# A change to a kernel

A Trainium2 kernel in raw Bass. Each change is traced through the code before it is run; then its result is given, and at the end why.

## The inputs

From the reference program:

~~~python
D_MODEL = 1024
BATCH = 1
SEQ = 512
DEPTH = 1
CHUNK = 64
EPS = 1e-6
FFN_DIM = 2816
GLA_HEADS = 4
GLA_DK = D_MODEL // 2
GLA_DV = D_MODEL
GLA_HK = GLA_DK // GLA_HEADS
GLA_HV = GLA_DV // GLA_HEADS
GLA_GK_RANK = 16
GLA_GATE_NORM = 16.0
SSM_D_INNER = 2 * D_MODEL
SSM_HEADDIM = 64
SSM_HEADS = SSM_D_INNER // SSM_HEADDIM
SSM_GROUPS = 8
SSM_HPG = SSM_HEADS // SSM_GROUPS
SSM_DSTATE = 128
SSM_CONV = 4
SSM_CONV_DIM = SSM_D_INNER + 2 * SSM_GROUPS * SSM_DSTATE
ATT_HEADS = 16
ATT_HD = D_MODEL // ATT_HEADS
ATT_W = ATT_HEADS * ATT_HD
ATT_LEFT_CHUNKS = 8
ATT_MAX_REL = 256
N_BRANCH = 3
IN_SIZES = (GLA_DK, GLA_DK, GLA_DV, GLA_DV, GLA_GK_RANK, SSM_D_INNER, SSM_CONV_DIM, SSM_HEADS, ATT_W, ATT_W, ATT_W, N_BRANCH * D_MODEL)
N_IN = sum(IN_SIZES)
kernel_name = 'hybrid_gla_ssd_chunkattn_macaron'
F32 = jnp.float32
~~~

The reference program's inputs, by name, type and shape:

~~~text
x: float32 [1, 512, 1024]
ffn1_norm: float32 [1, 1024]
ffn1_w_gate: float32 [1, 1024, 2816]
ffn1_w_up: float32 [1, 1024, 2816]
ffn1_w_down: float32 [1, 2816, 1024]
mix_norm: float32 [1, 1024]
w_in: float32 [1, 1024, 15408]
gla_w_gk: float32 [1, 16, 512]
gla_b_gk: float32 [1, 512]
gla_norm: float32 [1, 256]
ssm_conv_w: float32 [1, 4, 4096]
ssm_conv_b: float32 [1, 4096]
ssm_dt_bias: float32 [1, 32]
ssm_A_log: float32 [1, 32]
ssm_D: float32 [1, 32]
ssm_norm: float32 [1, 2048]
attn_rel_bias: float32 [1, 513, 16]
gate_bias: float32 [1, 3072]
w_branch_gla: float32 [1, 1024, 1024]
w_branch_ssm: float32 [1, 2048, 1024]
w_branch_attn: float32 [1, 1024, 1024]
w_out: float32 [1, 1024, 1024]
ffn2_norm: float32 [1, 1024]
ffn2_w_gate: float32 [1, 1024, 2816]
ffn2_w_up: float32 [1, 1024, 2816]
ffn2_w_down: float32 [1, 2816, 1024]
final_norm: float32 [1024]
~~~

## The kernel

This version passes the check below. Parts that the changes do not touch are left out, as marked.

~~~python
from contextlib import ExitStack
import numpy as np
import concourse.bass as bass
from concourse import mybir
F32 = mybir.dt.float32
F32R = mybir.dt.float32r
ALU = mybir.AluOpType
ACT = mybir.ActivationFunctionType
P = 128
T = 512
D = 1024
KT = D // P
FFN = 2816
FT = FFN // P
TT = T // P
CH = 64
NCH = T // CH
HG = 4
NG = 8
HPG = 4
# ... lines 21 to 33 left out
N_SMALL = N_DOWN1 + 3 * KT
N_SSM = N_SMALL + 1
# ... lines 36 to 75 left out
ROUND = {
    "scalar": {
        "conv_begun": 4, "conv_tanh": 4, "x_copied": 1, "b_copied": 1, "decay_exp": 1, "z_tanh": 2,
        "ssm_squares": 4, "ssm_scaled_act": 2, "ssm_hi": 2,
        "gla_exp": 1, "gla_kt_copied": 1, "gla_r_tanh": 2, "gla_squares": 4, "gla_hi": 2,
        "att_qk_hi": 4, "att_p": 4, "att_pt_a": 4, "att_hi": 2,
# ... lines 82 to 93 stand in the diff
        "gla_a_done": 1, "gla_kt_turned": 1, "gla_u_done": 2, "gla_o_done": 1, "gla_turned": 1,
        "att_s": 2, "att_s_mid": 2, "att_turned": 4, "att_pv": 2,
    },
}
PER = {name: k for sems in ROUND.values() for name, k in sems.items()}
def after(name, r, j=0):
    return PER[name] * (r + 1) + j + 1
def last(name, r):
    return PER[name] * (r + 1) + PER[name] if not isinstance(r, int) or r >= 0 else PER[name]
def build(nc, a, out):
    ctx = ExitStack()
    with ctx:
        def sb(name, shape, dt=F32, stack=None):
            return (stack or ctx).enter_context(nc.sbuf_tensor(name, shape, dt))
        h = sb("h", [P, KT, T])
        r = ExitStack()
        UH = sb("UH", [P, KT, T], F32R, r)
        UL = sb("UL", [P, KT, T], F32R, r)
        r.close()
        r = ExitStack()
        GH = sb("GH", [P, KT, T], F32R, r)
# ... lines 115 to 126 stand in the diff
        WH01 = sb("WH01", [P, 2 * SLAB + TM_LATER], F32R)
        causal = sb("causal", [P, CH])
        half_gate_bias = sb("half_gate_bias", [P, 3 * KT])
# ... lines 130 to 136 left out
        ggrp = sb("ggrp", [P, 8])
# ... lines 138 to 155 left out
        gsc = sb("gsc", [P, 24, HPG])
# ... lines 157 to 167 left out
        early.close()
# ... lines 169 to 171 left out
        r = ExitStack()
# ... lines 173 to 175 left out
        HL = sb("HL", [P, FT, T], F32R, r)
        hid = sb("hid", [P, RING, T], F32, r)
        r.close()
# ... lines 179 to 191 stand in the diff
        BT = sb("BT", [P, T], F32, w)
        CT = sb("CT", [P, T], F32, w)
        CV = sb("CV", [P, 2, T], F32, w)
        TH = sb("TH", [P, 2, T], F32, w)
        ZS = sb("ZS", [P, TT, 256], F32, w)
        prep = ExitStack()
        dtv = sb("dtv", [P, T], F32, prep)
        dtw = sb("dtw", [P, 6, P], F32, prep)
        prep.close()
        XDT = sb("XDT", [P, TT, 256], F32, w)
        XTE = sb("XTE", [P, TT, 256], F32, w)
        prep = ExitStack()
        un = sb("un", [P, KT, T], F32, prep)
        prep.close()
        XD = sb("XD", [P, TT, 256], F32, w)
# ... lines 207 to 214 left out
        Y = sb("Y", [P, TT, 256], F32, w)
# ... lines 216 to 262 left out
        G = ctx.enter_context(nc.psum_tensor("G", [P, 3, T], F32))
        I01 = ctx.enter_context(nc.psum_tensor("I01", [P, 2 * T], F32))
        I2 = ctx.enter_context(nc.psum_tensor("I2", [P, T], F32))
        I34 = ctx.enter_context(nc.psum_tensor("I34", [P, 2 * T], F32))
        kept_rows = nc.dram_tensor("kept_rows", (2, TT * HS, CH), F32, kind="Internal").ap()
        sems = {}
        def sem(name):
            sems[name] = ctx.enter_context(nc.semaphore(name))
            return sems[name]
        slab_landed = [sem(f"slab_landed{s}") for s in range(RING)]
        split_hi, split_lo, slab_done = sem("split_hi"), sem("split_lo"), sem("slab_done")
        g_free = [sem(f"g_free{s}") for s in range(3)]
        gate_scaled, gate_ready, gate_rms, hid_ready, hh_ready, hl_ready = (
            sem("gate_scaled"), sem("gate_ready"), sem("gate_rms"), sem("hid_ready"), sem("hh_ready"), sem("hl_ready"))
        h_updated, squared, acc_updated = sem("h_updated"), sem("squared"), sem("acc_updated")
        acc_clear = sem("acc_clear")
        norm_sums, norm_var, norm_rstd, norm_bc = (
            sem("norm_sums"), sem("norm_var"), sem("norm_rstd"), sem("norm_bc"))
        ut_ready, uh_ready, ul_ready = sem("ut_ready"), sem("uh_ready"), sem("ul_ready")
        rms_ready, raw_taps, z_scaled, z_gated = (
            sem("rms_ready"), sem("raw_taps"), sem("z_scaled"), sem("z_gated"))
        x_landed = [sem(f"x_landed{m}") for m in range(KT)]
        first_landed, first_hi, first_lo, second_hi = (
            sem("first_landed"), sem("first_hi"), sem("first_lo"), sem("second_hi"))
# ... lines 287 to 293 stand in the diff
        dt_act, dt_dve, dt_pe = sem("dt_act"), sem("dt_dve"), sem("dt_pe")
        rows_turned, rows_copied, rows_kept, rows_landed, decay_bounded = (
            sem("rows_turned"), sem("rows_copied"), sem("rows_kept"), sem("rows_landed"), sem("decay_bounded"))
        gk_act, gk_dve, gk_pe, gk_pool = sem("gk_act"), sem("gk_dve"), sem("gk_pe"), sem("gk_pool")
        bias_landed = [sem(f"bias_landed{s}") for s in range(2)]
        bias_masked = sem("bias_masked")
        taps = sem("taps")
        for group in ROUND.values():
            for name in group:
                sem(name)
        def inc(ins, name):
            return ins.then_inc(sems[name], 1)
# ... lines 306 to 330 left out
        def _(sp):
# ... lines 332 to 336 left out
            sp.dma_start(cst[:, 0:C_CONV], a["cst"][:, 0:C_CONV]).then_inc(cst_landed, 16)
            cut = FIRST_PIECE * P
            sp.dma_start(RAW[:, 0, 0:cut], slabs[0, :, 0:cut]).then_inc(first_landed, 16)
            sp.dma_start(RAW[:, 0, cut:SLAB], slabs[0, :, cut:SLAB]).then_inc(slab_landed[0], 16)
            for m in range(X_BY_ACT, KT):
                sp.dma_start(h[:, m, :], a["x"][:, m, :]).then_inc(x_landed[m], 16)
            load(At(1))
            sp.wait_ge(x_landed[KT - 1], 16)
            load(At(2))
            sp.dma_start(cst[:, C_CONV:], a["cst"][:, C_CONV:]).then_inc(cst_rest, 16)
            sp.wait_ge(consts, N_CONSTS)
            for k in range(3):
                sp.dma_start(wgk_raw[32 * k:32 * k + 16, :], a["wgk"]).then_inc(wgk_landed, 16)
            def next_load(n):
                sp.wait_ge(split_lo, n.value - (RING - 1))
                load(n)
            def move_x(g):
# ... lines 354 to 361 stand in the diff
                    next_load(At(n))
                with sp.Fori(whole, end // RING) as i:
                    for j in range(RING):
                        next_load(At(j, i, RING))
                for n in range(end // RING * RING, end):
# ... lines 367 to 391 stand in the diff
                sp.dma_start(out[:, m:m + 2, HALVES[0]], h[:, m:m + 2, HALVES[0]]).then_inc(stored, 16)
            for m in range(1, KT, 2):
                sp.wait_ge(out_ready, KT + m + 1)
                sp.dma_start(out[:, m, HALVES[1]], h[:, m, HALVES[1]]).then_inc(stored, 16)
        @block.gpsimd
        def _(pool):
# ... lines 398 to 423 left out
                cols = slice(2 * half_no, 2 * half_no + 2)
                nc.gpsimd.tensor_tensor(rstd4[:, cols], var4[:, cols], minus_half[:, cols], ALU.pow).then_inc(norm_rstd, 1)
# ... lines 426 to 431 stand in the diff
                pool.wait_ge(sems["ssm_scaled_act"], last("ssm_scaled_act", g - 1))
                inc(nc.gpsimd.tensor_tensor(var4[:, 0:TT], ss4[:], four_eps[:], ALU.add), "ssm_var")
                pool.wait_ge(sems["ssm_var"], after("ssm_var", g))
                inc(nc.gpsimd.tensor_tensor(rstd4[:, 0:TT], var4[:, 0:TT], minus_half[:, 0:TT], ALU.pow), "ssm_rstd")
            def gla(hd):
                pool.wait_ge(sems["gla_var"], after("gla_var", hd))
                inc(nc.gpsimd.tensor_tensor(rstd4[:, 0:TT], var4[:, 0:TT], minus_half[:, 0:TT], ALU.pow), "gla_rstd")
            def ffn(f):
# ... lines 440 to 443 left out
                with pool.Fori(0, FT // 3) as i:
# ... lines 445 to 450 left out
            nc.gpsimd.tensor_tensor(WGK[32:64, :], wgk_raw[32:64, :], WGK[32:64, :].bitcast(F32),
                                    ALU.subtract).then_inc(wgk_split, 1)
# ... lines 453 to 462 stand in the diff
            for hd in range(HG - 1):
                gla(hd)
# ... lines 465 to 474 left out
        def _(pe):
# ... lines 476 to 542 left out
            def tm_tile(n, wn, j, thirds=range(3), source=(NH, NL)):
                if j == 0 and thirds[0] == 0:
                    need_hi(n)
                dst = G[:, (wn + j // 2).slot, (j % 2) * 256:(j % 2 + 1) * 256]
# ... lines 547 to 593 left out
            def last_half(half_no, steps):
                n0 = N_DOWN2 + 3 * (KT - 1)
                dst = (I01[:, T:T + 256], I34[:, 0:256])[half_no]
# ... lines 597 to 610 left out
            def ffn(f):
# ... lines 612 to 648 left out
                def down(m, t, c, n):
# ... lines 650 to 653 left out
                    blocks(I01[:, t * T:(t + 1) * T], n, *DOWN_K[c], HH, HL, c == 0, c == 2).then_inc(slab_done, 1)
# ... lines 655 to 687 left out
            def ssm_turn(g):
                pe.wait_ge(sems["conv_done"], last("conv_done", g))
                pe.wait_ge(sems["ssm_y"], last("ssm_y", g - 1))
# ... lines 691 to 699 left out
            def ssm_cb_u(g):
# ... lines 701 to 705 left out
                pe.wait_ge(sems["xte_ready"], after("xte_ready", g))
                pe.wait_ge(sems["xdt_ready"], after("xdt_ready", g))
# ... lines 708 to 712 left out
                pe.wait_ge(sems["ssm_y"], after("ssm_y", g - 1, 0))
# ... lines 714 to 724 left out
            def ssm_inter(g):
                pe.wait_ge(sems["ssm_chain"], last("ssm_chain", g))
                for c in range(NCH):
                    if c == NCH - 2:
                        pe.wait_ge(sems["m_ready"], after("m_ready", g))
# ... lines 730 to 811 left out
            pe.wait_ge(sems["ssm_lo"], last("ssm_lo", 3))
# ... lines 813 to 819 left out
            need_slab(n + 4)
            pe.wait_ge(sems["ssm_lo"], last("ssm_lo", NG - 2))
            output_part(n + 4, wn + 1, KT, 2 * KT - 2, SH, SL, False, False)
# ... lines 823 to 829 stand in the diff
                dst = (I01[:, 0:T], I01[:, T:], I34[:, 0:T], I34[:, T:])[hd]
                ins = mm(dst, WGK[:, hd * P:(hd + 1) * P], LR[:], start=True, stop=True)
            ins.then_inc(gk_pe, 1)
            output_part(n + 4, wn + 1, 2 * KT - 2, 2 * KT, SH, SL, False, True, KT - 2)
            output_part(n + 5, wn + 3, 2 * KT - 2, 2 * KT, SH, SL, False, True, KT - 2)
            with pe.Fori(0, 2) as i:
# ... lines 836 to 989 left out
        def _(act):
# ... lines 991 to 997 left out
            A = nc.scalar.activation
# ... lines 999 to 1005 left out
            def raw_hi(m, stage):
# ... lines 1007 to 1011 left out
                A(UH[:, bass.ds(m, 1), :].rearrange("p a t -> p (a t)"), h[:, bass.ds(m, 1), :].rearrange("p a t -> p (a t)"),
                  ACT.Copy, scale=cst[:, bass.ds((C_N1, C_NM, C_N2)[k] + m, 1)]).then_inc(uh_ready, 1)
            def square(m, k, slot, wait=True):
# ... lines 1015 to 1019 left out
                A(sq[:, slot, :], h[:, bass.ds(m, 1), :].rearrange("p a t -> p (a t)"), ACT.Square).then_inc(squared, 1)
# ... lines 1021 to 1025 left out
            def ffn(f):
# ... lines 1027 to 1029 left out
                def tile(ft, n, t, weights=True):
# ... lines 1031 to 1033 left out
                    A(hid[:, t, :], hid[:, t, :], ACT.Silu).then_inc(gate_ready, 1)
# ... lines 1035 to 1050 left out
                def down(m, n, t):
# ... lines 1052 to 1061 left out
                    if f and isinstance(m, int) and m == KT - 1:
                        act.wait_ge(acc_updated, 8 * 3 + m + 1)
                        for half_no in range(2):
                            act.wait_ge(h_updated, RES0 + 16 + KT + half_no)
                            cols = HALVES[half_no]
                            A(sq[:, t, cols], h[:, m, cols], ACT.Square).then_inc(squared, 1)
# ... lines 1068 to 1074 left out
            def dt_exp():
                act.wait_ge(cst_rest, 16)
                act.wait_ge(dt_dve, DT_ABS)
                A(dtw[:, 2, :], dtw[:, 1, :], ACT.Exp, scale=-1.0).then_inc(dt_act, 1)
                A(minus_a[:], cst[:, C_ALOG:C_ALOG + HS], ACT.Exp).then_inc(dt_act, 1)
# ... lines 1080 to 1091 left out
            def decays_bound(g):
                act.wait_ge(sems["seg_ready"], after("seg_ready", g))
                A(M[:], M[:], ACT.Relu, scale=-1.0).then_inc(decay_bounded, 1)
# ... lines 1095 to 1097 left out
            def decay_exps():
                act.wait_ge(dt_pe, 2)
                flat = SC[:].rearrange("p r h -> p (r h)")
                nc.scalar.copy(flat[:, 24 * HS:28 * HS], I34[:, 0:128]).then_inc(dt_act, 1)
                A(flat[:, 12 * HS:16 * HS], I34[:, 0:128], ACT.Exp).then_inc(dt_act, 1)
                A(flat[:, 8 * HS:12 * HS], I34[:, 128:256], ACT.Exp).then_inc(dt_act, 1)
                for odd, src in enumerate((I34[:, 256:384], I34[:, T:T + 128])):
                    A(SC[:, 16 + odd:24:2, :], src.rearrange("p (c h) -> p c h", h=HS), ACT.Exp).then_inc(dt_act, 1)
            def conv_begin(p, t, n, wn, weights=True):
# ... lines 1107 to 1112 left out
                act.wait_ge(sems["conv_done"], after("conv_done", p, t - 2))
# ... lines 1114 to 1133 left out
            def z_tanh(p, n, wn):
                act.wait_ge(slab_done, n.value + 2)
                act.wait_ge(sems["conv_done"], last("conv_done", p))
                for s in range(2):
                    inc(A(TH[:, s, :], G[:, (wn + s).slot, :], ACT.Tanh, scale=0.5), "z_tanh")
                hi(n + 3)
            def ssm_copy_exp(g, n=None):
# ... lines 1141 to 1155 stand in the diff
                act.wait_ge(sems["u_done"], last("u_done", g - 1))
                inc(nc.scalar.copy(BK[:].rearrange("p j c -> p (j c)"), I2[:]), "b_copied")
                if n is not None:
                    hi(n)
            def squares(src, dump, dst, name, g, scale=1.0):
                for j in range(TT):
                    act.wait_ge(sems[name], after(name, g, j - 1))
                    inc(A(dump[:], src(j), ACT.Square, scale=scale, accum_out=dst[:, j:j + 1]), name)
            def ssm_squares(g):
                act.wait_ge(sems["ssm_y"], last("ssm_y", g))
                act.wait_ge(sems["ssm_chain"], last("ssm_chain", g))
                squares(lambda j: Y[:, j, :], ssm_dump, ss4, "ssm_squares", g, 1.0 / 16)
            def ssm_scale(g):
                act.wait_ge(sems["ssm_rstd"], last("ssm_rstd", g))
# ... lines 1170 to 1176 left out
            ssm_norm_cols = [ggrp[:, f:f + 1] for f in range(2)]
            gla_norm_cols = [cst[:, C_GN + f:C_GN + f + 1] for f in range(2)]
            def gate_tanh(wn, slot, n, col):
                act.wait_ge(slab_done, n.value + 1)
                A(gate_th[:, slot, :], G[:, wn.slot, :], ACT.Tanh, bias=half_gate_bias[:, bass.ds(col, 1)],
                  scale=0.5).then_inc(g_free[wn.slot], 1)
# ... lines 1183 to 1212 left out
            def ssm_first():
# ... lines 1214 to 1230 left out
                raw_z(n + 4, wn + 4)
                conv_begin(1, 0, n + 6, wn + 6, False)
                ssm_copy_exp(0, n + 8)
                for s in range(2):
                    act.wait_ge(z_scaled, 2 * s + 2)
                    inc(A(Y[:, 2 * s:2 * s + 2, :], ZS[:, 2 * s:2 * s + 2, :], ACT.Tanh, scale=0.5), "z_tanh")
            def ssm_hi(g):
# ... lines 1238 to 1245 stand in the diff
                act.wait_ge(sems["ssm_turned"], last("ssm_turned", 0))
                for f in range(2):
                    inc(A(SH[:, 2 * NG - 2 + f, :], I34[:, f * T:(f + 1) * T], ACT.Copy, scale=ssm_norm_cols[f]), "ssm_hi")
            def ssm_round(p, n, wn, inner, not_last=True):
                first = isinstance(p, int) and p == 1
                for t in range(4):
                    if first and t == 0:
# ... lines 1253 to 1255 left out
                    if t == 0 and not first:
                        ssm_copy_exp(inner, n + 3)
                    if first and t == 1:
# ... lines 1259 to 1267 stand in the diff
                decays_bound(p)
                if not_last:
                    rows_load(p + 1)
# ... lines 1271 to 1274 left out
            ssm_round(1, At(N_SSM + 6), At(W_SSM + 6), 0)
            with act.Fori(0, NG - 3) as i:
                ssm_round(i + 2, At(N_SSM + 12, i, 6), At(W_SSM + 12, i, 6), i + 1)
            ssm_round(NG - 1, At(N_SSM + 6 * (NG - 1)), At(W_SSM + 6 * (NG - 1)), NG - 2, False)
            g = NG - 1
            n, wn = At(N_MERGE1), At(W_MERGE1)
            gate_tanh(wn, 0, n, KT)
            hi(n + 3)
# ... lines 1283 to 1290 stand in the diff
            for s in (6, 7, 8):
                hi(n + s)
            act.preload_act_table_set("natural_log_exp_and_others")
            for hd in range(HG):
                act.wait_ge(gk_dve, 2 * (hd + 1))
                A(EX[:, hd, :], EX[:, hd, :], ACT.Exp, scale=-1.0).then_inc(gk_act, 1)
                act.wait_ge(gk_act, 2 * hd + 1)
                A(EX[:, hd, :], EX[:, hd, :], ACT.Ln, bias=1.0).then_inc(gk_act, 1)
# ... lines 1299 to 1316 left out
            def gla_proj(p, n, wn, inner):
# ... lines 1318 to 1321 left out
                if inner is not None:
                    act.wait_ge(sems["gla_kt_turned"], after("gla_kt_turned", inner))
# ... lines 1324 to 1401 left out
            def merge2_part(nt, kind, n, wn, ahead=True):
# ... lines 1403 to 1406 left out
                if kind == 3:
                    act.wait_ge(m_final, nt + 1)
                    A(MH[:, bass.ds(nt, 1), :].rearrange("p a t -> p (a t)"),
                      merged[:, bass.ds(nt, 1), :].rearrange("p a t -> p (a t)"), ACT.Copy,
                      scale=0.5).then_inc(mh_ready, 1)
# ... lines 1412 to 1454 left out
        def _(dve):
# ... lines 1456 to 1462 left out
            def tile_of(ap, k):
                return ap[:, bass.ds(k, 1), :].rearrange("p a t -> p (a t)")
            def lo(n):
# ... lines 1466 to 1468 left out
                V.tensor_tensor(slab(WL, n), RAW[:, n.slot, :], slab(WH, n).bitcast(F32),
                                ALU.subtract).then_inc(split_lo, 1)
# ... lines 1471 to 1477 left out
            def raw_lo(m, stage):
                dve.wait_ge(uh_ready, 8 * stage + m + 1)
                col = (C_N1, C_NM, None, C_N2)[stage]
                V.scalar_tensor_tensor(tile_of(UL, m), tile_of(h, m), cst[:, bass.ds(col + m, 1)],
                                       tile_of(UH, m).bitcast(F32), ALU.mult, ALU.subtract).then_inc(ul_ready, 1)
# ... lines 1483 to 1485 left out
            def take_rms(k):
                dve.wait_ge(norm_bc, k + 1)
                V.tensor_copy(rms[:], I34[:, 0:T]).then_inc(rms_ready, 1)
# ... lines 1489 to 1512 left out
            def ffn(f):
                n0, nd = (N_FFN1, N_DOWN1) if f == 0 else (N_FFN2, N_DOWN2)
                def tile(ft, n, t):
                    first = isinstance(ft, int) and ft == 0
# ... lines 1517 to 1535 left out
                    V.tensor_tensor(tile_of(HL, ft), hid[:, t, :], tile_of(HH, ft).bitcast(F32),
                                    ALU.subtract).then_inc(hl_ready, 1)
# ... lines 1538 to 1615 left out
            def norm_mixer():
# ... lines 1617 to 1619 left out
                def scaled_lo(m):
                    dve.wait_ge(uh_ready, 16 + m + 1)
                    V.tensor_tensor(NL[:, m, :], un[:, m, :], NH[:, m, :].bitcast(F32),
                                    ALU.subtract).then_inc(ul_ready, 1)
# ... lines 1624 to 1653 left out
                V.tensor_tensor(LR[64:LR_ROWS, :], dtv[64:LR_ROWS, :], LR[64:LR_ROWS, :].bitcast(F32),
                                ALU.subtract).then_inc(lr_ready, 1)
# ... lines 1656 to 1661 left out
            def group_scalars(g):
                inc(V.tensor_copy(gsc[:], SC[:, 0:24, bass.ds(HPG * g, HPG)]), "group_const")
                dve.wait_ge(sems["group_const"], after("group_const", g))
            def decay_logs(g):
                dve.wait_ge(rows_landed, 32 * (g + 1))
                dve.wait_ge(sems["intra_done"], last("intra_done", g - 1))
                inc(V.tensor_tensor(M[:], cum_rows[:].rearrange("p (j r t) -> p j r t", j=TT, t=CH),
                                    bc(SC[:, 24:28, bass.ds(HPG * g, HPG)], CH), ALU.subtract), "seg_ready")
            def group_norm(g):
                dve.wait_ge(sems["x_copied"], last("x_copied", g - 1))
                inc(V.tensor_copy(ggrp[:, 2:6], cst[:, bass.ds(C_GRP + 6 * g + 2, 4)]), "group_norm")
            def group_gain(g):
# ... lines 1674 to 1696 stand in the diff
            def conv_taps(p, t, n, wn, taps_back=(1, 2, 3)):
                raw = isinstance(p, int) and p == 0
                cv, src = CV[:, t % 2, :], raw_x(t) if raw else G[:, wn.slot, :]
# ... lines 1700 to 1710 left out
            def conv_silu(p, t):
# ... lines 1712 to 1717 left out
                dst = (XT[:, 0, :], XT[:, 1, :], BT[:], CT[:])[t]
                inc(V.scalar_tensor_tensor(dst, TH[:, t % 2, :], 1.0, CV[:, t % 2, :], ALU.add, ALU.mult), "conv_done")
# ... lines 1720 to 1724 left out
                                           ALU.mult).then_inc(g_free[(wn + s).slot], 1)
            def rows(k):
                return bc(gsc[:, 4 * k:4 * k + 4, :].rearrange("p j r -> p (j r)"), CH)
# ... lines 1728 to 1752 stand in the diff
                inc(V.tensor_tensor(CBM[:], I2[:, 0:256].rearrange("p (j t) -> p j t", t=CH),
                                    causal[:].unsqueeze(1).to_broadcast([P, TT, CH]), ALU.mult), "cb_masked")
            def ssm_m(g):
                dve.wait_ge(sems["cb_masked"], after("cb_masked", g))
                dve.wait_ge(sems["decay_exp"], after("decay_exp", g))
                inc(V.tensor_tensor(M[:], M[:], CBM[:].unsqueeze(2).to_broadcast([P, TT, HPG, CH]), ALU.mult),
                    "m_ready")
            def ssm_chain(g):
# ... lines 1761 to 1763 left out
                for c in range(7):
# ... lines 1765 to 1767 left out
                        inc(V.tensor_copy(SS[:, 1, :], u), "ssm_chain")
                        k += 1
                    else:
                        dve.wait_ge(sems["ssm_chain"], after("ssm_chain", g, k - 1))
# ... lines 1772 to 1774 left out
                        dve.wait_ge(sems["ssm_chain"], after("ssm_chain", g, k - 1))
                        inc(V.tensor_tensor(SS[:, c + 1, :], ST[:], u, ALU.add), "ssm_chain")
                        k += 1
                assert k == PER["ssm_chain"]
            def ssm_y(g):
                dve.wait_ge(sems["inter_done"], after("inter_done", g))
                if not isinstance(g, int) or g > 0:
                    dve.wait_ge(y_blocks, g)
                yf = Y[:].rearrange("p j c -> p (j c)")
                inc(V.tensor_tensor(heads(yf), heads(I34[:]), rows(3), ALU.mult), "ssm_y")
                dve.wait_ge(sems["ssm_y"], after("ssm_y", g, 0))
                dve.wait_ge(sems["intra_done"], after("intra_done", g))
                inc(V.tensor_tensor(yf, yf, I01[:], ALU.add), "ssm_y")
                dve.wait_ge(sems["ssm_y"], after("ssm_y", g, 1))
                dve.wait_ge(sems["x_copied"], after("x_copied", g))
                inc(V.tensor_tensor(yf, yf, XD[:].rearrange("p j c -> p (j c)"), ALU.add), "ssm_y")
                dve.wait_ge(sems["ssm_y"], after("ssm_y", g, 2))
                inc(V.tensor_tensor(yf, yf, ZS[:].rearrange("p j c -> p (j c)"), ALU.mult), "ssm_y")
            def ssm_scale(g):
                dve.wait_ge(sems["ssm_rstd"], last("ssm_rstd", g))
                for j in range(TT // 2, TT):
                    inc(V.tensor_scalar(Y[:, j, :], Y[:, j, :], rstd4[:, j:j + 1], None, ALU.mult), "ssm_scaled")
            def evict_lo(src, dH, dL, k0, scale, hi_name, g, name):
                for f in range(2):
                    dve.wait_ge(sems[hi_name], after(hi_name, g, f))
                    inc(V.scalar_tensor_tensor(tile_of(dL, k0 + f), src[:, f * T:(f + 1) * T], scale[f],
                                               tile_of(dH, k0 + f).bitcast(F32), ALU.mult, ALU.subtract), name)
            def take_output(wn, gate_wn, n, slot, nt):
                dve.wait_ge(g_free[gate_wn.slot], gate_wn.read)
                dve.wait_ge(slab_done, n.value + 1)
                dst = gate_th[:, slot, :] if nt is None else tile_of(merged, nt)
                V.scalar_tensor_tensor(dst, gate_th[:, slot, :], 1.0, G[:, wn.slot, :],
                                       ALU.add, ALU.mult).then_inc(g_free[wn.slot], 1)
            def merge2_part(nt, kind, n, wn, gate_wn):
# ... lines 1809 to 1815 left out
                if kind == 3:
                    dve.wait_ge(mh_ready, nt + 1)
                    V.scalar_tensor_tensor(tile_of(ML, nt), tile_of(merged, nt), 0.5, tile_of(MH, nt).bitcast(F32),
                                           ALU.mult, ALU.subtract).then_inc(ml_ready, 1)
# ... lines 1820 to 1830 left out
            V.tensor_tensor(slab(WL, At(0))[:, 0:cut], RAW[:, 0, 0:cut], slab(WH, At(0))[:, 0:cut].bitcast(F32),
                            ALU.subtract).then_inc(first_lo, 1)
            raw_lo(1, 0)
            dve.wait_ge(split_hi, 1)
            V.tensor_tensor(slab(WL, At(0))[:, cut:SLAB], RAW[:, 0, cut:SLAB], slab(WH, At(0))[:, cut:SLAB].bitcast(F32),
                            ALU.subtract).then_inc(split_lo, 1)
# ... lines 1837 to 1864 left out
            def first_z():
                for s in range(2):
                    z = ZS[:, 2 * s:2 * s + 2, :]
                    dve.wait_ge(sems["z_tanh"], after("z_tanh", 0, s))
                    V.scalar_tensor_tensor(z, Y[:, 2 * s:2 * s + 2, :], 1.0, z, ALU.add, ALU.mult).then_inc(z_gated, 1)
                dve.wait_ge(z_gated, 2)
            def ssm_round(p, n, wn, inner):
                first = isinstance(p, int)
# ... lines 1873 to 1875 left out
                for t in range(4):
                    if t == 2 and first:
                        lo(n + 5)
                    if t == 1 and first:
                        ssm_cb(inner)
                        ssm_chain(inner)
                    if t or not first:
                        conv_taps(p, t, n + t, wn + t)
                    if t == 1 and first:
                        ssm_m(inner)
                    if t == 0 and not first:
# ... lines 1887 to 1894 stand in the diff
                        ssm_m(inner)
                    if t == 2 and first:
# ... lines 1897 to 1902 stand in the diff
                        ssm_y(inner)
                if first:
                    ssm_scale(inner)
                decay_logs(p)
                if not first:
                    ssm_scale(inner)
                turn_y(inner)
                z_silu(p, wn + 4)
                lo(n + 7)
# ... lines 1912 to 1918 stand in the diff
            ssm_first()
            ssm_round(1, At(N_SSM + 6), At(W_SSM + 6), 0)
            with dve.Fori(0, NG - 2) as i:
                taps_n[0] = 0
                taps_base[0] = 8 * i + 16
                ssm_round(i + 2, At(N_SSM + 12, i, 6), At(W_SSM + 12, i, 6), i + 1)
            g = NG - 1
# ... lines 1926 to 1929 left out
            ssm_cb(g)
            ssm_chain(g)
            ssm_m(g)
# ... lines 1933 to 1939 stand in the diff
            lo(n + 6)
            take_output(wn + 1, wn, n + 4, 0, 0)
            lo(n + 7)
# ... lines 1943 to 1945 left out
            for hd in range(HG):
                src = (I01[:, 0:T], I01[:, T:], I34[:, 0:T], I34[:, T:])[hd]
# ... lines 1948 to 1961 left out
            for hd in range(HG):
                dve.wait_ge(gk_act, 2 * hd + 2)
                V.scalar_tensor_tensor(TB[:, hd % 2, :], BB[:, hd, :], 0.0, EX[:, hd, :], ALU.min,
                                       ALU.subtract).then_inc(gk_dve, 1)
# ... lines 1966 to 2017 left out
            def gla_out(hd):
                dve.wait_ge(sems["gla_squares"], last("gla_squares", hd))
                inc(V.tensor_scalar(var4[:, 0:TT], gss4[:], 4.0 / 256, 4 * EPS, ALU.mult, ALU.add), "gla_var")
                dve.wait_ge(sems["gla_rstd"], last("gla_rstd", hd))
# ... lines 2022 to 2027 left out
            def att_score(q, f, e):
# ... lines 2029 to 2033 left out
                for i in (3, 2, 0, 1):
                    o, wd = P_OFF[i], (i + 1) * P
                    inc(V.tensor_tensor_reduce(out=PR[:, e, o:o + wd], in0=head_psum(e, o, wd), in1=bias[:, e, T - wd:T],
                                               scale=1.0, scalar=-3.0e38, op0=ALU.add, op1=ALU.max,
# ... lines 2038 to 2059 left out
            def att_qk_lo(q, t):
# ... lines 2061 to 2064 left out
                V.scalar_tensor_tensor((AQL, AKL)[kind][:, f, :], G[:, wn.slot, :], (ATT_SCALE, 1.0)[kind],
                                       (AQH, AKH)[kind][:, f, :].bitcast(F32), ALU.mult,
                                       ALU.subtract).then_inc(g_free[wn.slot], 1)
# ... lines 2068 to 2126 left out
def score_order():
    starts = []
    for e, tiles in enumerate(((3, 2, 1, 0), (1, 3, 2, 0))):
        at = 0
# ... lines 2131 to 2134 left out
    return tuple((e, i, which) for at, e, i, which in sorted(starts, key=lambda s: s[:2]))
# ... lines 2136 to 2151 left out
    return np.concatenate(parts, axis=1).reshape(-1, P, SLAB)
# ... lines 2153 to 2158 left out
    for at in (0, 32, 64):
# ... lines 2160 to 2223 left out
~~~

## The check

Each version is built for the chip and then run in the instruction-level simulator with its race detector on. The run must end, and the outputs must be finite and agree with the reference within bounds. A version can fail by a data race, a semaphore race, a deadlock, NaN or inf, wrong values, a read of memory that it has not written, or a refusal by the build. The simulator fills memory that was never written with NaN and refuses most reads of bytes that still belong to an earlier tile. The race detector takes semaphore waits and drains, with what follows from them, as order. Queue order serves between TensorE's matmuls and transposes, except in the row-tile case below; on another engine it does not order a compute instruction's write after an earlier compute instruction's read, whatever the distance. It also counts as data races, when nothing orders them, two engines on one PSUM bank and 32-partition quadrant, reads included; two matmuls from different row tiles of one tiling mode into one bank and quadrant; and two Pool instructions in which different Q7 cores both read or both write the same 16 partitions, the cores being counted from each operand's start partition. A wait on an engine's compute instruction covers its earlier compute instructions. Most reads of SBUF or PSUM bytes last written under another tensor's name are refused, padding included.

## Change 1, to the kernel above

~~~diff
--- before.py
+++ after.py
@@ -82,12 +82,12 @@
     },
     "vector": {
         "conv_const": 1, "group_const": 1, "group_norm": 1, "group_gain": 1, "seg_ready": 1, "xdt_ready": 1, "xte_ready": 1, "cb_masked": 1,
-        "m_ready": 1, "conv_done": 4, "ssm_chain": 13, "ssm_y": 4, "ssm_scaled": 2, "ssm_lo": 2,
+        "m_ready": 1, "conv_done": 4, "ssm_chain": 13, "ssm_y": 4, "ssm_scaled": 2,
         "gla_t": 2, "gla_qh": 1, "gla_qt": 1, "gla_kh": 1, "gla_a_masked": 1, "gla_chain": 7, "gla_var": 1,
         "gla_o_ready": 4, "gla_lo": 2,
         "att_scored": 16, "att_neg": 4, "att_recip": 4, "att_scaled": 16, "att_pt_b": 6, "att_lo": 2,
     },
-    "gpsimd": {"ssm_var": 1, "ssm_rstd": 1, "gla_rstd": 1},
+    "gpsimd": {"ssm_lo": 2, "ssm_var": 1, "ssm_rstd": 1, "gla_rstd": 1},
     "tensor": {
         "xb_turned": 1, "cb_done": 1, "u_done": 2, "intra_done": 1, "inter_done": 1,
         "ssm_turned": 1,
@@ -115,12 +115,10 @@
         GL = sb("GL", [P, KT, T], F32R, r)
         r.close()
         r = ExitStack()
-        sb("y_turned_at", [P, 2 * NG - 4, T], F32, r)
-        y_turned = sb("y_turned", [P, 2 * TT, P], F32, r)
-        r.close()
-        r = ExitStack()
-        sb("x_turned_at", [P, 2 * NG - 2, T], F32, r)
-        x_turned = sb("x_turned", [P, 8, P], F32, r)
+        x_turned = sb("x_turned", [P, 4, 2 * TT, 32], F32, r)
+        x_tokens = sb("x_tokens", [P, 4, 2 * TT, 32], F32, r)
+        y_turned = sb("y_turned", [P, 4, 2 * TT, 32], F32, r)
+        y_rows = sb("y_rows", [P, 4, 2 * TT, 32], F32, r)
         r.close()
         SH = sb("SH", [P, 2 * NG, T], F32R)
         RAW = sb("RAW", [P, RING, SLAB])
@@ -179,13 +177,6 @@
         NH = sb("NH", [P, KT, T], F32R)
         NL = sb("NL", [P, KT, T], F32R)
         r = ExitStack()
-        w = ExitStack()
-        sb("x_tokens_at", [P, 2 * NG - 2, T], F32, w)
-        x_tokens = sb("x_tokens", [P, TT, 256], F32, w)
-        w.close()
-        w = ExitStack()
-        SU = sb("SU", [P, 2 * NG, T], F32, w)
-        w.close()
         SL = sb("SL", [P, 2 * NG, T], F32R, r)
         w = ExitStack()
         XT = sb("XT", [P, 2, T], F32, w)
@@ -287,7 +278,7 @@
         cst_landed, cst_rest, wgk_landed, wgk_split, lr_split = (
             sem("cst_landed"), sem("cst_rest"), sem("wgk_landed"), sem("wgk_split"), sem("lr_split"))
         x_blocks, x_moved = sem("x_blocks"), sem("x_moved")
-        y_blocks, y_moved = sem("y_blocks"), sem("y_moved")
+        y_blocks, y_moved, ssm_lo_end = sem("y_blocks"), sem("y_moved"), sem("ssm_lo_end")
         consts, half_bias, lr_ready = sem("consts"), sem("half_bias"), sem("lr_ready")
         m_sum, m_final, mh_ready, ml_ready = sem("m_sum"), sem("m_final"), sem("mh_ready"), sem("ml_ready")
         out_ready, stored, last_done = sem("out_ready"), sem("stored"), sem("last_done")
@@ -354,8 +345,7 @@
                 sp.wait_ge(x_blocks, g)
                 for b in range(4):
                     for q in range(4):
-                        sp.dma_start(x_tokens[32 * q:32 * q + 32, :, :].rearrange("p j (f c) -> p (j f) c", f=2)[:, :, 32 * b:32 * b + 32],
-                                     x_turned[32 * b:32 * b + 32, :, 32 * q:32 * q + 32]).then_inc(x_moved, 16)
+                        sp.dma_start(x_tokens[32 * q:32 * q + 32, b], x_turned[32 * b:32 * b + 32, q]).then_inc(x_moved, 16)
             def loads(begin, end):
                 whole = -(-begin // RING)
                 for n in range(begin, whole * RING):
@@ -367,25 +357,24 @@
                     next_load(At(n))
             def move_y(g, parts):
                 sp.wait_ge(y_blocks, g + 1)
+                if parts[0] == 0 and (not isinstance(g, int) or g > 0):
+                    sp.wait_ge(sems["ssm_lo"], last("ssm_lo", g - 1))
                 for b in parts:
                     for q in range(4):
-                        sp.dma_start(SU[32 * q:32 * q + 32, bass.ds(2 * g, 2), :].rearrange("p f (j c) -> p (f j) c", c=P)[:, :, 32 * b:32 * b + 32],
-                                     y_turned[32 * b:32 * b + 32, :, 32 * q:32 * q + 32]).then_inc(y_moved, 16)
-            ahead = N_SSM + 15
+                        sp.dma_start(y_rows[32 * q:32 * q + 32, b], y_turned[32 * b:32 * b + 32, q]).then_inc(y_moved, 16)
+            ahead = N_SSM + 14
             loads(RING, ahead)
             move_x(1)
             next_load(At(ahead))
-            move_y(0, (0, 1))
             next_load(At(ahead + 1))
-            move_y(0, (2, 3))
+            move_y(0, (0, 1, 2, 3))
             with sp.Fori(0, NG - 2) as i:
                 for j in range(2, 6):
                     next_load(At(ahead + j, i, 6))
                 move_x(i + 2)
                 next_load(At(ahead + 6, i, 6))
-                move_y(i + 1, (0, 1))
                 next_load(At(ahead + 7, i, 6))
-                move_y(i + 1, (2, 3))
+                move_y(i + 1, (0, 1, 2, 3))
             loads(ahead + 6 * (NG - 2) + 2, N_SLABS)
             for m in range(0, KT, 2):
                 sp.wait_ge(out_ready, m + 2)
@@ -426,6 +415,16 @@
             def norm(k):
                 pool.wait_ge(norm_var, k + 1)
                 nc.gpsimd.tensor_tensor(rstd4[:, 0:TT], var4[:, 0:TT], minus_half[:, 0:TT], ALU.pow).then_inc(norm_rstd, 1)
+            def ssm_lo(g):
+                for f in range(2):
+                    pool.wait_ge(sems["ssm_hi"], after("ssm_hi", g, f))
+                    for j in range(TT):
+                        ins = nc.gpsimd.scalar_tensor_tensor(
+                            SL[:, bass.ds(2 * g + f, 1), j * P:(j + 1) * P].rearrange("p a (b c) -> p (a b) c", c=32),
+                            y_rows[:, :, TT * f + j, :], ggrp[:, f:f + 1],
+                            SH[:, bass.ds(2 * g + f, 1), j * P:(j + 1) * P].rearrange("p a (b c) -> p (a b) c", c=32).bitcast(F32),
+                            ALU.mult, ALU.subtract)
+                    inc(ins, "ssm_lo")
             def ssm(g):
                 pool.wait_ge(sems["ssm_squares"], last("ssm_squares", g))
                 pool.wait_ge(sems["ssm_scaled"], last("ssm_scaled", g - 1))
@@ -453,10 +452,11 @@
             pool.wait_ge(wgk_split, 2)
             ffn(0)
             norm(1)
-            with pool.Fori(0, NG - 1) as i:
+            ssm(0)
+            with pool.Fori(1, NG) as i:
+                ssm_lo(i - 1)
                 ssm(i)
-            ssm(NG - 1)
-            pool.wait_ge(sems["ssm_lo"], last("ssm_lo", NG - 1))
+            pool.wait_ge(ssm_lo_end, 2)
             nc.gpsimd.memset(RM[:], 1.0).then_inc(gk_pool, 1)
             pool.wait_ge(gk_pool, 1)
             nc.gpsimd.memset(RM[:].rearrange("p (c t) -> p c t", t=CH)[:, :, 0:1], 0.0).then_inc(gk_pool, 1)
@@ -823,7 +823,7 @@
             ssm_turn_back(g)
             need_slab(n + 5)
             output_part(n + 5, wn + 3, KT, 2 * KT - 2, SH, SL, False, False)
-            pe.wait_ge(sems["ssm_lo"], last("ssm_lo", NG - 1))
+            pe.wait_ge(ssm_lo_end, 2)
             pe.wait_ge(lr_ready, 1)
             pe.wait_ge(wgk_split, 2)
             for hd in range(HG):
@@ -1141,15 +1141,19 @@
                 initial = isinstance(g, int) and g == 0
                 if initial:
                     act.wait_ge(sems["xb_turned"], after("xb_turned", g))
-                    source = I01[:].rearrange("p (j c) -> p j c", j=TT)
                 else:
                     act.wait_ge(x_moved, 256 * g)
-                    source = x_tokens
                 act.wait_ge(sems["ssm_y"], last("ssm_y", g - 1))
                 act.wait_ge(sems["group_norm"], after("group_norm", g))
                 for rr in range(HPG):
-                    ins = A(XD[:, :, rr * CH:(rr + 1) * CH], source[:, :, rr * CH:(rr + 1) * CH], ACT.Copy,
-                            scale=ggrp[:, 2 + rr:3 + rr])
+                    if initial:
+                        dst = XD[:, :, rr * CH:(rr + 1) * CH]
+                        source = I01[:].rearrange("p (j c) -> p j c", j=TT)[:, :, rr * CH:(rr + 1) * CH]
+                    else:
+                        dst = XD[:, :, rr * CH:(rr + 1) * CH].rearrange("p j (b c) -> p j b c", c=32)
+                        source = x_tokens.rearrange("p b (j f) c -> p f j b c", f=2)[
+                            :, rr // 2, :, 2 * (rr % 2):2 * (rr % 2) + 2, :]
+                    ins = A(dst, source, ACT.Copy, scale=ggrp[:, 2 + rr:3 + rr])
                 inc(ins, "x_copied")
                 if not initial:
                     act.wait_ge(sems["xb_turned"], after("xb_turned", g))
@@ -1238,8 +1242,8 @@
                 act.wait_ge(sems["group_gain"], after("group_gain", g))
                 act.wait_ge(y_moved, 256 * (g + 1))
                 for f in range(2):
-                    inc(A(SH[:, bass.ds(2 * g + f, 1), :].rearrange("p a t -> p (a t)"),
-                          SU[:, bass.ds(2 * g + f, 1), :].rearrange("p a t -> p (a t)"),
+                    inc(A(SH[:, bass.ds(2 * g + f, 1), :].rearrange("p a (j b c) -> p (a j) b c", b=4, c=32),
+                          y_rows[:, :, TT * f:TT * f + TT, :].rearrange("p b j c -> p j b c"),
                           ACT.Copy, scale=ssm_norm_cols[f]), "ssm_hi")
             def ssm_hi_last():
                 act.wait_ge(sems["group_gain"], after("group_gain", NG - 1))
@@ -1259,9 +1263,9 @@
                         decays_bound(0)
                         rows_load(1)
                         decays(0)
+                    if t == 2 and not first:
+                        ssm_hi(inner - 1)
                     if t == 3:
-                        if not first:
-                            ssm_hi(inner - 1)
                         ssm_squares(inner)
                     conv_tanh(p, t, wn + t)
                 ssm_scale(inner)
@@ -1283,8 +1287,8 @@
             ssm_copy_exp(g)
             hi(n + 4)
             gate_tanh(wn + 2, 1, n + 2, KT + 1)
+            ssm_hi(g - 1)
             hi(n + 5)
-            ssm_hi(g - 1)
             ssm_squares(g)
             ssm_scale(g)
             ssm_hi_last()
@@ -1674,23 +1678,21 @@
                 dve.wait_ge(sems["ssm_hi"], last("ssm_hi", g - 1))
                 dve.wait_ge(sems["ssm_lo"], last("ssm_lo", g - 1))
                 inc(V.tensor_copy(ggrp[:, 0:2], cst[:, bass.ds(C_GRP + 6 * g, 2)]), "group_gain")
-            def ssm_lo(g):
-                dve.wait_ge(sems["group_gain"], after("group_gain", g))
-                dve.wait_ge(y_moved, 256 * (g + 1))
-                for f in range(2):
-                    dve.wait_ge(sems["ssm_hi"], after("ssm_hi", g, f))
-                    inc(V.scalar_tensor_tensor(tile_of(SL, 2 * g + f), tile_of(SU, 2 * g + f), ssm_norm_cols[f],
-                                               tile_of(SH, 2 * g + f).bitcast(F32), ALU.mult, ALU.subtract), "ssm_lo")
             def ssm_lo_last():
                 dve.wait_ge(sems["group_gain"], after("group_gain", NG - 1))
-                evict_lo(I34, SH, SL, 2 * NG - 2, ssm_norm_cols, "ssm_hi", NG - 1, "ssm_lo")
+                for f in range(2):
+                    dve.wait_ge(sems["ssm_hi"], after("ssm_hi", NG - 1, f))
+                    V.scalar_tensor_tensor(SL[:, 2 * NG - 2 + f, :], I34[:, f * T:(f + 1) * T], ssm_norm_cols[f],
+                                           SH[:, 2 * NG - 2 + f, :].bitcast(F32), ALU.mult,
+                                           ALU.subtract).then_inc(ssm_lo_end, 1)
             def turn_y(g):
                 dve.wait_ge(sems["ssm_scaled"], last("ssm_scaled", g))
                 dve.wait_ge(sems["ssm_scaled_act"], last("ssm_scaled_act", g))
                 if not isinstance(g, int) or g > 0:
                     dve.wait_ge(y_moved, 256 * g)
                 for f in range(2):
-                    ins = V.transpose(y_turned[:, TT * f:TT * f + TT, :], Y[:, :, f * P:(f + 1) * P])
+                    ins = V.transpose(y_turned[:, :, TT * f:TT * f + TT, :].rearrange("p q j c -> p j q c"),
+                                      Y[:, :, f * P:(f + 1) * P].rearrange("p j (q c) -> p j q c", c=32))
                 ins.then_inc(y_blocks, 1)
             taps_n = [0]
             taps_base = [0]
@@ -1728,25 +1730,33 @@
             def heads(ap):
                 return ap.rearrange("p (q c) -> p q c", c=CH)
             def ssm_x(g):
-                if isinstance(g, int) and g == 0:
-                    source = heads(I01[:])
+                initial = isinstance(g, int) and g == 0
+                if initial:
                     dve.wait_ge(sems["x_copied"], after("x_copied", g))
                 else:
-                    source = x_tokens.rearrange("p j (r c) -> p (j r) c", c=CH)
                     dve.wait_ge(x_moved, 256 * g)
                 dve.wait_ge(sems["u_done"], last("u_done", g - 1))
-                inc(V.tensor_tensor(XTE[:].rearrange("p j (r c) -> p (j r) c", c=CH), source, rows(2),
-                                    ALU.mult), "xte_ready")
-                dve.wait_ge(sems["intra_done"], last("intra_done", g - 1))
-                inc(V.tensor_tensor(XDT[:].rearrange("p j (r c) -> p (j r) c", c=CH), source, rows(1),
-                                    ALU.mult), "xdt_ready")
+                for dst, k, name in ((XTE, 2, "xte_ready"), (XDT, 1, "xdt_ready")):
+                    if k == 1:
+                        dve.wait_ge(sems["intra_done"], last("intra_done", g - 1))
+                    if initial:
+                        ins = V.tensor_tensor(dst[:].rearrange("p j (r c) -> p (j r) c", c=CH), heads(I01[:]), rows(k),
+                                              ALU.mult)
+                    else:
+                        for s in range(2):
+                            by_tile = gsc[:, 4 * k:4 * k + 4, :].rearrange("p j (f s) -> p s (j f)", s=2)[:, s, :]
+                            ins = V.tensor_tensor(
+                                dst[:].rearrange("p j (f s b c) -> p s b (j f) c", f=2, s=2, c=32)[:, s],
+                                x_tokens[:, 2 * s:2 * s + 2],
+                                by_tile.unsqueeze(1).unsqueeze(3).to_broadcast([P, 2, 2 * TT, 32]), ALU.mult)
+                    inc(ins, name)
             def turn_x(g):
                 dve.wait_ge(sems["conv_done"], after("conv_done", g, 1))
                 dve.wait_ge(x_moved, 256 * (g - 1))
                 dve.wait_ge(sems["x_copied"], after("x_copied", g - 1))
                 for f in range(2):
-                    ins = V.transpose(x_turned.rearrange("p (j f) c -> p f j c", f=2)[:, f, :, :],
-                                      XT[:, f, :].rearrange("p (j c) -> p j c", c=P))
+                    ins = V.transpose(x_turned.rearrange("p q (j f) c -> p f j q c", f=2)[:, f],
+                                      XT[:, f, :].rearrange("p (j q c) -> p j q c", q=4, c=32))
                 ins.then_inc(x_blocks, 1)
             def ssm_cb(g):
                 dve.wait_ge(sems["cb_done"], after("cb_done", g))
@@ -1887,8 +1897,6 @@
                         ssm_x(inner)
                     if t != 2 or not first:
                         lo(n + t + 3)
-                    if t == 2:
-                        turn_x(p)
                     if t == 1 and not first:
                         ssm_cb(inner)
                         ssm_chain(inner)
@@ -1897,6 +1905,8 @@
                         first_z()
                         ssm_y(inner)
                     conv_silu(p, t)
+                    if t == 1:
+                        turn_x(p)
                     if t == 0 and first:
                         decay_logs(0)
                     if t == 2 and not first:
@@ -1912,7 +1922,6 @@
                 group_scalars(p)
                 lo(n + 8)
                 if not first:
-                    ssm_lo(inner - 1)
                     group_gain(inner)
             ssm_norm_cols = [ggrp[:, f:f + 1] for f in range(2)]
             gla_norm_cols = [cst[:, C_GN + f:C_GN + f + 1] for f in range(2)]
@@ -1933,7 +1942,6 @@
             lo(n + 4)
             ssm_y(g)
             lo(n + 5)
-            ssm_lo(g - 1)
             group_gain(g)
             ssm_scale(g)
             ssm_lo_last()
~~~

### Trace

1. The diff, in order.
- ROUND: `ssm_lo` moves from the vector group to gpsimd, count 2.
- SBUF: the pads `y_turned_at` and `x_turned_at` go. `x_turned`, `x_tokens`, `y_turned` and `y_rows`, each [P, 4, 8, 32], sit in a stack that closes just before `SH`. The `x_tokens` and `SU` overlays of `SL` go.
- Semaphores: `ssm_lo_end` is new.
- SP: `move_x` and `move_y` use contiguous blocks. `move_y` takes a wait on `ssm_lo`. `ahead` goes from N_SSM + 15 to N_SSM + 14, and the two half moves of y become one.
- Pool: `ssm_lo(g)` is added and the loop becomes `ssm(0)`, then `ssm_lo(i - 1)`, `ssm(i)` for i = 1..7.
- PE: one wait becomes `ssm_lo_end` ≥ 2.
- ACT: `ssm_copy_exp` and `ssm_hi` read the new layouts. `ssm_hi(inner - 1)` moves from t == 3 to t == 2, and in the tail before `hi(n + 5)`.
- DVE: `ssm_lo` goes, `ssm_lo_last` counts `ssm_lo_end`, `turn_y`, `ssm_x` and `turn_x` are re-indexed, and `turn_x(p)` moves to after `conv_silu(p, 1)`.

2. Counts of `ssm_lo`. Pool runs `ssm_lo(0)` to `ssm_lo(6)`, two counts each. `after(name, r)` starts from PER, so last(6) is 2·7 + 2 = 16. PE waits `last("ssm_lo", 3)` and `last("ssm_lo", NG - 2)`, and `group_gain(7)` waits last(6); all are met. Group 7 is counted by `ssm_lo_end`, twice, and its two printed waiters ask for 2. The first PER counts are given in lines left out. The counts close.

3. Does Pool's order deadlock? In the round with p = 2, inner = 1, ACT does `ssm_hi(0)` at t == 2, then `ssm_squares(1)` at t == 3. Pool does `ssm_lo(0)` (needs `ssm_hi(0)`), then `ssm(1)` (needs `ssm_squares(1)`): the same order. DVE's `group_gain(1)` waits for `ssm_lo(0)` at the end of round 2, after all of these. `ssm_hi(0)` needs `y_moved` 256, which needs `y_blocks` 1 from `turn_y(0)` in round 1. In the tail, `ssm_hi(6)` precedes `ssm_squares(7)`, as Pool wants. The value of RING is left out, so the slab prefetch is not summed. No cycle shows.

4. Reuse of `y_rows`. `move_y(g)` waits `ssm_lo` last(g - 1). Each increment sits on the j = 3 instruction, covering the earlier three, and Pool had waited on both `ssm_hi` counts, so ACT's reads are covered too. `y_turned` is rewritten by `turn_y(g)` only after `y_moved` 256·g. Closed.

5. Reuse of `x_tokens` and `x_turned` among themselves. `turn_x(g)` waits `x_moved` 256·(g - 1) and `x_copied` of g - 1. DVE's `ssm_x(g - 1)` ran at t == 0 of the same round, before `turn_x` at t == 1. So `move_x(g)`, waiting on `x_blocks`, follows every reader of the old tokens. `conv_done` after(g, 1) is the `conv_silu` just issued. Closed.

6. Index check. In `x_tokens` block b = 2s or 2s + 1 with tile (j f) holds head r = 2f + s. `source` takes `rr // 2` for f and `2 * (rr % 2)` for b, and `by_tile` splits r as (f s). These agree. The `XTE`/`XDT` operands have three free dims with broadcast scalars. `SL` and `SH` slices on Pool are [P, 4, 32] against `y_rows[:, :, TT * f + j, :]`, also [P, 4, 32]. All are SBUF, which Pool may access. The Trainium skill does not say whether the build takes this fused form on Pool.

7. Where do the four new buffers lie? UH and UL take 2·8·512·4 = 32768 bytes, close, and GH and GL take the same place. The third stack opens there, closes, and `SH` [P, 16, 512] (32768 bytes) is allocated there. In the passing code `y_turned_at` is 2·NG - 4 = 12 tiles of 2048 bytes, so `y_turned` lay on SH tiles 12 and 13. `x_turned_at` is 14 tiles, so `x_turned` lay on tiles 14 and 15. Those tiles are written last, by groups 6 and 7; the pads confirm the overlay with `SH`.

8. Without pads, each buffer is 4·8·32·4 = 4096 bytes, two tiles of SH. `x_turned` is SH tiles 0-1, `x_tokens` 2-3, `y_turned` 4-5, `y_rows` 6-7. `ssm_hi(g)` writes tiles 2g and 2g + 1. So `ssm_hi(0)` writes over `x_turned`, `ssm_hi(1)` over `x_tokens`, `ssm_hi(2)` over `y_turned`, and `ssm_hi(3)` over `y_rows`, the very buffer it reads.

9. Is `x_turned` dead when `ssm_hi(0)` runs? Round 2 says no. DVE after `conv_silu(2, 1)` runs `turn_x(2)`, writing `x_turned`; SP's `move_x(2)` reads it. ACT at t == 2 of round 2 runs `ssm_hi(0)`, writing SH tiles 0 and 1, the same bytes.

10. Is there an order between the two writes? `turn_x(2)` waits on `conv_done`, `x_moved` 256 and `x_copied` of 1; ACT gave that `x_copied` at t == 0, before `ssm_hi(0)`, so it does not cover it. `ssm_hi(0)` waits on `group_gain` of 0 and `y_moved` 256. `move_y(0)` precedes `move_x(2)` in SP's program, so `y_moved` 256 does not depend on `x_blocks` 2. The printed wait near t == 2 on ACT, `after("conv_done", p, t - 2)`, asks for `conv_silu(2, 0)`, before `turn_x(2)`. An order through lines 1253-1267's left-out part would have to name `x_blocks`, a later DVE count or a count that follows from one of these; no printed line does. DVE and ACT thus write the same bytes unordered, and the DMA read of `move_x(2)` is unordered with ACT's write as well.

11. What if some left-out wait did order them? If `turn_x(2)` came first, `move_x(2)` could still be reading when ACT writes; if `ssm_hi(0)` came first, Pool's `ssm_lo(0)` reads SH under bytes that `turn_x(2)` may have rewritten. By the end `turn_x(3)` to `turn_x(7)` rewrite SH tiles 0-1, and PE reads `SH` for the output only after them. That would be a read of bytes last written under another name, certain on every schedule.

12. Other places. The removed `SU` overlay leaves `SL` written only by Pool and by `ssm_lo_last`, on separate tiles, with no reader before them in the printed lines. `ggrp` columns 0-1 are rewritten by `group_gain(g)` after both `ssm_hi` and `ssm_lo` of g - 1.

13. Weighing. The overlay of the four transfer buffers on SH tiles 0-7 is a certain fault. It is met in round 2, where ACT's write of SH tiles 0-1 conflicts with DVE's `turn_x(2)` and SP's read. The unordered pair of writes comes before any refused read follows from it, so a data race is the likeliest report, with a read of another tensor's bytes next.

Verdict before the run: it fails with a data race (chance of passing: 4 in 100).

### Result

The version was refused by the build.

~~~text
ValueError: I-397: Engine Pool is invalid for TensorScalarPtr instruction. Must be DVE. A scalar_tensor_tensor runs only on the Vector engine (DVE), and the compiler refuses the program. Use nc.vector.scalar_tensor_tensor
  line 2228, in kernel: build(nc, aps, out)
  line 385, in build: @block.gpsimd
  line 457, in _: ssm_lo(i - 1)
  line 422, in ssm_lo: ins = nc.gpsimd.scalar_tensor_tensor(
~~~

## Trying a fix

The message names Pool for a TensorScalarPtr instruction: line 457 calls `ssm_lo(i - 1)` and line 422 issues `nc.gpsimd.scalar_tensor_tensor`, a form that only DVE runs. The change set this off by moving that fused instruction with the work. Pool can use two `tensor_tensor` instructions with a semaphore between them; the product can stay in `y_rows`, which ACT has read by the `ssm_hi` wait.

The refusal hides the overlay of steps 7 and 8. Four 4096-byte buffers lie on `SH` tiles 0 to 7 while `ssm_hi` writes those tiles. `y_turned` and `x_turned` belong on `SH` tiles 12 to 15, `y_rows` on `SL` 14 and 15, and `x_tokens` on `SL` 12 and 13, where Pool must await DVE's readers.

~~~diff
--- before.py
+++ after.py
@@ -116,8 +116,7 @@
         r.close()
         r = ExitStack()
+        sb("y_turned_at", [P, 2 * NG - 4, T], F32, r)
+        y_turned = sb("y_turned", [P, 4, 2 * TT, 32], F32, r)
         x_turned = sb("x_turned", [P, 4, 2 * TT, 32], F32, r)
-        x_tokens = sb("x_tokens", [P, 4, 2 * TT, 32], F32, r)
-        y_turned = sb("y_turned", [P, 4, 2 * TT, 32], F32, r)
-        y_rows = sb("y_rows", [P, 4, 2 * TT, 32], F32, r)
         r.close()
         SH = sb("SH", [P, 2 * NG, T], F32R)
@@ -178,4 +177,9 @@
         NL = sb("NL", [P, KT, T], F32R)
         r = ExitStack()
+        w = ExitStack()
+        sb("x_tokens_at", [P, 2 * NG - 4, T], F32, w)
+        x_tokens = sb("x_tokens", [P, 4, 2 * TT, 32], F32, w)
+        y_rows = sb("y_rows", [P, 4, 2 * TT, 32], F32, w)
+        w.close()
         SL = sb("SL", [P, 2 * NG, T], F32R, r)
         w = ExitStack()
@@ -280,4 +284,5 @@
         x_blocks, x_moved = sem("x_blocks"), sem("x_moved")
         y_blocks, y_moved, ssm_lo_end = sem("y_blocks"), sem("y_moved"), sem("ssm_lo_end")
+        y_rows_scaled = sem("y_rows_scaled")
         consts, half_bias, lr_ready = sem("consts"), sem("half_bias"), sem("lr_ready")
         m_sum, m_final, mh_ready, ml_ready = sem("m_sum"), sem("m_final"), sem("mh_ready"), sem("ml_ready")
@@ -417,12 +422,17 @@
                 nc.gpsimd.tensor_tensor(rstd4[:, 0:TT], var4[:, 0:TT], minus_half[:, 0:TT], ALU.pow).then_inc(norm_rstd, 1)
             def ssm_lo(g):
+                pool.wait_ge(sems["xdt_ready"], after("xdt_ready", g + 1))
                 for f in range(2):
                     pool.wait_ge(sems["ssm_hi"], after("ssm_hi", g, f))
+                    rows_f = y_rows[:, :, TT * f:TT * f + TT, :]
+                    gain = ggrp[:, f:f + 1].unsqueeze(2).unsqueeze(3).to_broadcast([P, 4, TT, 32])
+                    nc.gpsimd.tensor_tensor(rows_f, rows_f, gain, ALU.mult).then_inc(y_rows_scaled, 1)
+                    pool.wait_ge(y_rows_scaled, 2 * g + f + 1)
                     for j in range(TT):
-                        ins = nc.gpsimd.scalar_tensor_tensor(
+                        ins = nc.gpsimd.tensor_tensor(
                             SL[:, bass.ds(2 * g + f, 1), j * P:(j + 1) * P].rearrange("p a (b c) -> p (a b) c", c=32),
-                            y_rows[:, :, TT * f + j, :], ggrp[:, f:f + 1],
+                            y_rows[:, :, TT * f + j, :],
                             SH[:, bass.ds(2 * g + f, 1), j * P:(j + 1) * P].rearrange("p a (b c) -> p (a b) c", c=32).bitcast(F32),
-                            ALU.mult, ALU.subtract)
+                            ALU.subtract)
                     inc(ins, "ssm_lo")
             def ssm(g):
~~~

Pool already subtracts into a split operand with `tensor_tensor`, so the refused form is gone. The four buffers add no space, and each place is overwritten only after its last reader: the `xdt_ready` wait orders DVE's reads of `x_tokens`, and `ssm_hi` orders ACT's. That wait likely rests on `ssm_x(7)` in the left-out tail. Remaining risks are the broadcast gain on Pool, the unbuilt DVE layouts and the left-out waits of the new schedule, so passing is somewhat likelier than not. Chance of passing: 62 in 100.

The patched version passed the check.

The run confirms that the patched version builds, ends and agrees with the reference; it was not run on a chip. The patch cures the refusal and keeps the change's aim. The `xdt_ready` wait stands in each `ssm_lo(g)`, though only `g` = 6 writes tiles 12 and 13 of `SL`. That wait rests partly on left-out tail lines, as the forecast says. No run tested the buffer moves alone.

## Why change 1 failed

An instruction form must exist on the engine that issues it, and the build settles that before any slot, count or order matters. The rule comes from the message: Pool may not issue a `scalar_tensor_tensor`, which runs only on the Vector engine.

In the passing kernel the same arithmetic ran on the Vector engine, through `V.scalar_tensor_tensor`, and that protected it.

On a chip. The build refuses this version, so no program exists and nothing reaches a chip.

The trace in hindsight. Step 6 met the cause and left it as an open question about the fused form on Pool. It checked shape and memory but not whether the engine has the instruction, and step 13 dropped the doubt without weighing a refusal, which precedes any simulated access. The printed code gave the warning: every other visible `scalar_tensor_tensor` is on `V`, while Pool's other printed compute calls are `tensor_tensor` and `memset`.

The arithmetic of steps 2, 7 and 8 recounts correctly. The overlay of steps 7 and 8 follows from the printed sizes, while the missing order of steps 10 and 11 rests partly on left-out lines. The build stopped first, so the fault was not run, and the patched version removes it together with the refusal. Step 13's choice of a data race as the likeliest report, and the verdict that repeats it, are therefore wrong.

To carry over. When a change moves an operation to another engine, check that the new engine accepts that very instruction before tracing data or semaphores. A `scalar_tensor_tensor` is refused on Pool, while a plain `tensor_tensor` multiply and subtract built and passed.
